# A change to a kernel

A Trainium2 kernel in raw Bass. Each change is traced through the code before it is run; then its result is given, and at the end why.

## The inputs

From the reference program:

~~~python
D_MODEL = 1024
BATCH = 1
SEQ = 256
DEPTH = 2
DIFF_HEADS = 4
DIFF_QK_DIM = 64
DIFF_V_DIM = 2 * DIFF_QK_DIM
DIFF_WIDTH = DIFF_HEADS * DIFF_V_DIM
MLA_HEADS = 8
MLA_NOPE_DIM = 64
MLA_ROPE_DIM = 32
MLA_V_DIM = 64
MLA_Q_RANK = 384
MLA_KV_RANK = 256
MLA_WIDTH = MLA_HEADS * MLA_V_DIM
MIX_WIDTH = DIFF_WIDTH + MLA_WIDTH
ROPE_THETA = 10000.0
IN_DQ = DIFF_HEADS * 2 * DIFF_QK_DIM
IN_DK = DIFF_HEADS * 2 * DIFF_QK_DIM
IN_DV = DIFF_WIDTH
IN_MQ = MLA_Q_RANK
IN_MKV = MLA_KV_RANK + MLA_ROPE_DIM
IN_WIDTH = IN_DQ + IN_DK + IN_DV + IN_MQ + IN_MKV
N_BUCKETS = 32
MAX_EXACT = 16
MAX_DISTANCE = 128
D_FF = 2816
N_EXPERTS = 8
TOP_K = 2
Q_BLOCK = 128
NORM_EPS = 1e-6
ADA_CHUNKS = 6
kernel_name = 'hybrid_diffattn_mla_moe_adaln'
~~~

The reference program's inputs, by name, type and shape:

~~~text
x: float32 [1, 256, 1024]
c: float32 [1, 1024]
positions: int32 [1, 256]
w_ada: float32 [2, 1024, 6144]
b_ada: float32 [2, 6144]
g_attn: float32 [2, 1024]
w_in: float32 [2, 1024, 2208]
diff_lambda: float32 [2, 4, 64]
diff_subln_g: float32 [2, 128]
rel_bias: float32 [32, 4]
mla_q_norm: float32 [2, 384]
w_uq: float32 [2, 384, 768]
mla_kv_norm: float32 [2, 256]
w_ukv: float32 [2, 256, 1024]
w_o: float32 [2, 1024, 1024]
g_ffn: float32 [2, 1024]
ffn_w1: float32 [1, 1024, 2816]
ffn_w3: float32 [1, 1024, 2816]
ffn_w2: float32 [1, 2816, 1024]
moe_router: float32 [1, 1024, 8]
moe_w1: float32 [1, 8, 1024, 2816]
moe_w3: float32 [1, 8, 1024, 2816]
moe_w2: float32 [1, 8, 2816, 1024]
g_final: float32 [1024]
~~~

## The kernel

This version passes the check below. Parts that the changes do not touch are left out, as marked.

~~~python
import math
from contextlib import ExitStack
import concourse.bass as bass
from concourse import mybir
F32 = mybir.dt.float32
F32R = mybir.dt.float32r
I32 = mybir.dt.int32
U32 = mybir.dt.uint32
ALU = mybir.AluOpType
ACT = mybir.ActivationFunctionType
AX = mybir.AxisListType
P = 128
D = 1024
SEQ = 256
TILES = SEQ // P
KC = D // P
DEPTH = 2
DIFF_HEADS = 4
MLA_HEADS = 8
QK = 64
ROPE = 32
HALF = ROPE // 2
MD = QK + ROPE
Q_RANK = 384
KV_RANK = 256
MKV = KV_RANK + ROPE
BUCKETS = 32
D_FF = 2816
FB = 256
BLOCKS = D_FF // FB
EXPERTS = 8
SLOTS = P
MAX_OVER = (2 * SEQ) // (SLOTS + 1)
MAX_PASS = EXPERTS + MAX_OVER
EPS = 1e-6
MASKED = -1e30
NB = 512
UNIT = 2048
RAW = 11
HIS = 3
THETA = 10000.0
LAM_INIT = [0.8 - 0.6 * math.exp(-0.3 * l) for l in range(DEPTH)]
THRESHOLDS = list(range(1, 17)) + [math.ceil(16 * 8 ** ((b - 16) / 16) - 1e-9) for b in range(17, BUCKETS)]
IN_GROUPS = [("mq", 1536, Q_RANK), ("mkv", 1920, MKV), ("dq", 0, 512), ("dk", 512, 512), ("dv", 1024, 512)]
def static_units():
    units = []
    def ada(l, g):
        units.extend((("ada", l, g, kh), UNIT, False) for kh in range(2))
# ... lines 49 to 52 left out
        for gi, (_, _, w) in enumerate(IN_GROUPS):
# ... lines 54 to 69 left out
def ffn_order():
    out = []
    for j in range(BLOCKS):
        out += [("A", j), ("B", j)] + ([("C", j - 1)] if j else [])
    return out + [("C", BLOCKS - 1)]
CONSTS = {}
# ... lines 76 to 79 left out
N_CONST = _at
COLS = {}
# ... lines 82 to 86 left out
N_COLS = _at
def build(nc, x_in, pos_in, pos_cols, consts_in, cols_in, b_ada, rel_bias, diff_lambda, g_final, w_static, w_moe, out):
    UN = static_units()
    N_STATIC = len(UN)
    unit_of = {name: n for n, (name, _, _) in enumerate(UN)}
    offset, at = [], 0
    for _, cols, _ in UN:
        offset.append(at)
        at += P * cols
    split_units = [n for n, u in enumerate(UN) if u[2]]
    split_of = {UN[n][0]: h for h, n in enumerate(split_units)}
    N_SPLIT = len(split_units)
    FFN = ffn_order()
    UPP = len(FFN)
    ffn_index = {name: r for r, name in enumerate(FFN)}
    assert UPP % RAW == 0 and UPP % HIS == 0
    with ExitStack() as ctx:
        top = [(nc.sbuf_base + 63) // 64 * 64]
        def at_offset(name, shape, dt, offset):
            return nc.alloc_sbuf_tensor_at(name, shape, dt, offset=offset).ap()
        def size(shape):
            n = 4
            for s in shape[1:]:
                n *= s
            return (n + 31) // 32 * 32
        def sb(name, shape, dt=F32):
            t = at_offset(name, shape, dt, top[0])
            top[0] += size(shape)
            return t
        raw_at = top[0]
        raw = sb("raw", [P, RAW, UNIT])
        w_lo = at_offset("w_lo", [P, RAW, UNIT], F32R, raw_at)
        w_hi = sb("w_hi", [P, HIS, UNIT], F32R)
        x = sb("x", [P, TILES, D])
        TH = sb("TH", [P, KC, SEQ], F32R)
        TL = sb("TL", [P, KC, SEQ], F32R)
# ... lines 123 to 127 left out
        cols = sb("cols", [P, N_COLS])
# ... lines 129 to 212 left out
        over = sb("over", [P, EXPERTS])
# ... lines 214 to 219 left out
        bank = [ctx.enter_context(nc.psum_tensor(f"bank{i}", [P, NB], F32)) for i in range(8)]
        bank = [b[:] for b in bank]
        ADA = bank[7]
        def const(name):
            return consts[:, CONSTS[name][0]:CONSTS[name][1]]
        def col(name):
            return cols[:, COLS[name][0]:COLS[name][1]]
# ... lines 227 to 232 left out
        def sem(name):
            return ctx.enter_context(nc.semaphore(name))
# ... lines 235 to 237 left out
        hi_ready, lo_ready, unit_done = sem("hi_ready"), sem("lo_ready"), sem("unit_done")
# ... lines 239 to 244 left out
        kn_done, acc_act, acc_dve = sem("kn_done"), sem("acc_act"), sem("acc_dve")
# ... lines 246 to 283 left out
        NS = len(steps)
        def n_keys(s):
            return P * (steps[s][2] + 1)
        def wait(eng, s, value):
            if not isinstance(value, int) or value > 0:
                eng.wait_ge(s, value)
        class Unit:
            def __init__(self, name, p=None):
                if p is None:
                    self.n = unit_of[name]
                    self.slot, self.cols = self.n % RAW, UN[self.n][1]
                    self.loaded = 16 * (self.n // RAW + 1)
                    self.done = self.n + 1
                    self.split = UN[self.n][2]
                    if self.split:
                        self.h = split_of[name]
                        self.hi_slot, self.ready = self.h % HIS, self.h + 1
                        self.hi_free = split_units[self.h - HIS] + 1 if self.h >= HIS else 0
                else:
                    r = name
                    n = N_STATIC + r
                    self.slot, self.cols, self.split = n % RAW, UNIT, True
                    self.loaded = p * (16 * UPP // RAW) + 16 * (n // RAW + 1)
                    self.done = p * UPP + (n + 1)
                    self.hi_slot = (N_SPLIT + r) % HIS
                    self.ready = p * UPP + (N_SPLIT + r + 1)
                    self.hi_free = p * UPP + (n + 1 - HIS)
        def act_hi(eng, u):
            eng.wait_ge(raw_loaded[u.slot], u.loaded)
            wait(eng, unit_done, u.hi_free)
            nc.scalar.activation(w_hi[:, u.hi_slot, 0:u.cols], raw[:, u.slot, 0:u.cols], ACT.Copy).then_inc(hi_ready, 1)
        def dve_lo(eng, u):
            eng.wait_ge(hi_ready, u.ready)
            nc.vector.tensor_tensor(w_lo[:, u.slot, 0:u.cols], raw[:, u.slot, 0:u.cols],
                                    w_hi[:, u.hi_slot, 0:u.cols].bitcast(F32), ALU.subtract).then_inc(lo_ready, 1)
        def split_unit(h):
            return Unit(UN[split_units[h]][0])
        def acc_last(group):
            kind, l, *n = group
            return Unit({"in": ("in", l, *n, 1), "uq": ("uq", l, *n), "v": ("ukv", l), "wo": ("wo", l, *n, 1)}[kind])
        H_WO = [split_of[("wo", l, 0, 0)] for l in range(DEPTH)]
        block = ctx.enter_context(nc.Block())
        @block.sync
        def _(sp):
            sp.dma_start(x[:], x_in.rearrange("o (t p) n -> p (o t) n", p=P)).then_inc(x_loaded, 16)
            for n, (name, c, _) in enumerate(UN):
                if name == ("A", 3):
                    sp.wait_ge(acc_dve, 2)
                    sp.dma_start(gate_a[:], b_ada[1:2, 2 * D:3 * D].broadcast_to([P, D])).then_inc(gate_a_row, 16)
                if name == ("wo", 1, 0, 0):
                    sp.wait_ge(ffn_added, 1)
                    sp.dma_start(gate_f[:], b_ada[1:2, 5 * D:6 * D].broadcast_to([P, D])).then_inc(gate_f_row, 16)
                wait(sp, unit_done, n - RAW + 1)
                sp.dma_start(raw[:, n % RAW, 0:c],
                             w_static[offset[n]:offset[n] + P * c].rearrange("(p c) -> p c", p=P)).then_inc(raw_loaded[n % RAW], 16)
            def expert_units(p, expert):
                for r in range(UPP):
                    n = N_STATIC + r
                    sp.wait_ge(unit_done, p * UPP + (n - RAW + 1))
                    sp.dma_start(raw[:, n % RAW, :], w_moe[bass.ds(expert, 1), r].rearrange("e p c -> p (e c)"))\
                        .then_inc(raw_loaded[n % RAW], 16)
            expert_units(0, 0)
            sp.wait_ge(tables, 1)
            n_pass = sp.value_load(pass_i[0:1, MAX_PASS + 1:MAX_PASS + 2], min_val=EXPERTS, max_val=MAX_PASS)
            with sp.Fori(1, n_pass) as p:
                expert = sp.value_load(pass_i[0:1, bass.ds(p, 1)], min_val=0, max_val=EXPERTS - 1)
                expert_units(p, expert)
            sp.wait_ge(acc_dve, 4)
            sp.dma_start(gate_a[:], g_final.unsqueeze(0).broadcast_to([P, D])).then_inc(gate_a_row, 16)
            for t in range(TILES):
                sp.wait_ge(final_ready, t + 1)
                sp.dma_start(out[0, t * P:(t + 1) * P, :], xn[:, t, :]).then_inc(stored, 16)
            sp.wait_ge(stored, 16 * TILES)
        @block.gpsimd
        def _(pool):
            nc.gpsimd.memset(neg_half[:], -0.5).then_inc(pool_step, 1)
            pool.wait_ge(pool_step, 1)
            done = 1
            for (kind, l), r in rms.items():
                parts = {"lat": [(0, 2, Q_RANK), (2, 4, KV_RANK)], "sub": [(0, 8, 2 * QK)]}.get(kind, [(0, 2, D)])
                pool.wait_ge(ssq_ready, r + 1)
                for a, b, width in parts:
                    nc.gpsimd.tensor_scalar(ms[:, r, a:b], ssq[:, r, a:b], 1.0 / width, EPS, ALU.mult, ALU.add).then_inc(pool_step, 1)
                    done += 1
                pool.wait_ge(pool_step, done)
                b = parts[-1][1]
                nc.gpsimd.tensor_tensor(rstd[:, r, 0:b], ms[:, r, 0:b], neg_half[:, 0:b], ALU.pow).then_inc(rstd_ready, 1)
        @block.scalar
        def _(act):
            act.dma_start(cols[:], cols_in).then_inc(small_loaded, 16)
            act.dma_start(consts[:], consts_in).then_inc(small_loaded, 16)
            act.dma_start(pos_i[:], pos_cols).then_inc(small_loaded, 16)
# ... lines 376 to 388 left out
            nc.scalar.activation(cos[:], ang_c[:], ACT.Sin).then_inc(trig, 1)
            def squares(event, parts):
                for i, (src, dst, c) in enumerate(parts):
                    ins = nc.scalar.activation(dst, src, ACT.Square, accum_out=ssq[:, rms[event], c:c + 1])
                ins.then_inc(ssq_ready, 1)
            def x_squares(event):
                squares(event, [(x[:, t, :], xn[:, t, :], t) for t in range(TILES)])
            def ada_partials(G):
                act.wait_ge(unit_done, Unit(("ada", *ada_groups[G], 1)).done)
                wait(act, ada_comb, G - 1)
                nc.scalar.activation(ada_p[:, G % 2, :], ADA, ACT.Copy).then_inc(ada_part, 1)
            def evac_split(fill, scale, shift):
                f, s = fill_of[fill], sfill_of[fill]
                act.wait_ge(filled, f + 1)
                wait(act, split_t, 2 * (s - 1))
                for i in range(len(scale)):
                    ins = nc.scalar.activation(h32[:, s % 2, i * SEQ:(i + 1) * SEQ], bank[4 + f % 3][:, i * SEQ:(i + 1) * SEQ],
                                               ACT.Identity, bias=shift[i] if shift else 0.0, scale=scale[i])
                ins.then_inc(evacuated, 1)
            def evac_copy(fill, dst, rows=P):
                f = fill_of[fill]
                act.wait_ge(filled, f + 1)
                nc.scalar.activation(dst, bank[4 + f % 3][0:rows, :], ACT.Copy).then_inc(evacuated, 1)
            def evac_h(kind, l):
                k = 2 * l + (kind == "f")
                base = 24 if kind == "f" else 0
                act.wait_ge(mod_ready, k + 1)
                for i in range(4):
                    c = [2 * i, 2 * i + 1]
                    evac_split((kind, l, i), [mod_a[:, k, j:j + 1] for j in c], [mod[:, l, base + j:base + j + 1] for j in c])
            def evac_acc(group, dst0, dst1, width, view=None):
                q = acc_of[group]
                if group[0] == "kn":
                    act.wait_ge(kn_done, group[1] + 1)
                else:
                    act.wait_ge(unit_done, acc_last(group).done)
                for t, dst in ((0, dst0), (1, dst1)):
                    src = bank[2 * (q % 2) + t][:, 0:width]
                    ins = nc.scalar.activation(dst, view(src) if view else src, ACT.Copy)
                ins.then_inc(acc_act, 1)
            def attention(l):
                def copy_pT(s):
                    S = NS * l + s
                    act.wait_ge(pT_filled, S + 1)
                    wait(act, pv_done, S - 1)
                    w = 2 * n_keys(s)
                    nc.scalar.activation(pT[s % 2][:, 0:w], bank[3 + s % 2][:, 0:w], ACT.Copy).then_inc(pT_ready, 1)
                first = 4 if l == 0 else 22
                n_ada = 8 if l == 0 else 2
                for s in range(NS + 1):
                    S = NS * l + s
                    if s >= 2 and s % 2 == 0 and s // 2 <= n_ada:
                        ada_partials(first + s // 2 - 1)
                    if s < NS:
                        act.wait_ge(soft, 2 * (S + 1))
                        n = n_keys(s)
                        for hh in range(2):
                            nc.scalar.activation(probs[:, s % 3, hh, 0:n], probs[:, s % 3, hh, 0:n], ACT.Exp,
                                                 bias=neg_max[:, s, hh:hh + 1], accum_out=psum_p[:, s, hh:hh + 1]).then_inc(exped, 1)
                    if s:
                        copy_pT(s - 1)
# ... lines 450 to 505 left out
            def silu_part(j, tiles, up, base_s):
                act.wait_ge(unit_done, up.done)
                wait(act, act_done, base_s + tiles * j)
                for t in range(tiles):
                    b = bank[4 + t] if tiles == 2 else bank[2 + j % 2]
                    nc.scalar.activation(silu[:, t, :], b[:, 0:FB], ACT.Silu).then_inc(silu_done, 1)
            def aT_hi_part(j, tiles, base_h):
                act.wait_ge(aT_filled, base_h + (j + 1))
                b = bank[6 if tiles == 2 else 4]
                w = 2 * P * tiles
                nc.scalar.activation(aT[tiles][0][:, j % 2, 0:w], b[:, 0:w], ACT.Copy).then_inc(aT_hi_ready, 1)
            layer_attention(0)
            h0 = split_of[("A", 0)]
# ... lines 519 to 533 left out
            def evac_gathered(base):
                for b in range(2):
                    act.wait_ge(gathered, base * 2 + (b + 1))
                    if b == 0:
                        wait(act, xg_split, base * 2)
                    for c in range(4 * b, 4 * b + 4):
                        ins = nc.scalar.activation(xg32[:, c, :], bank[5 + b][:, (c % 4) * P:(c % 4 + 1) * P], ACT.Identity,
                                                   bias=mod[:, 1, 24 + c:25 + c], scale=mod_a[:, 3, c:c + 1])
                    ins.then_inc(xg_evac, 1)
# ... lines 543 to 575 left out
        def _(dve):
            steps_done = [0]
            def link(ins):
                steps_done[0] += 1
                ins.then_inc(dve_step, 1)
                dve.wait_ge(dve_step, steps_done[0])
            def mark(ins):
                steps_done[0] += 1
                ins.then_inc(dve_step, 1)
                return steps_done[0]
# ... lines 586 to 624 left out
            def bias_steps():
                for b in range(BUCKETS - 1):
                    wait(dve, dve_step, last_far[b % 2])
                    link(nc.vector.tensor_scalar(far[:, b % 2, :], dist[:], float(THRESHOLDS[b]), None, ALU.is_ge))
                    for h in range(DIFF_HEADS):
                        dve.wait_ge(dve_step, last_bias[h])
                        last_bias[h] = mark(nc.vector.scalar_tensor_tensor(
                            bias[:, h, :], far[:, b % 2, :], rb_step[:, b, h:h + 1], bias[:, h, :], ALU.mult, ALU.add))
                    last_far[b % 2] = last_bias[-1]
                    yield
            bias_work = bias_steps()
            def bias_more(n):
                for _ in range(n):
                    next(bias_work, None)
# ... lines 639 to 653 left out
            def normalise_x(event):
                r = rms[event]
                dve.wait_ge(rstd_ready, r + 1)
                for t in range(TILES):
                    ins = nc.vector.tensor_scalar(xn[:, t, :], x[:, t, :], rstd[:, r, t:t + 1], None, ALU.mult)
                ins.then_inc(xn_ready, 1)
            def split_fill(fill, chunk, n):
                f, s = fill_of[fill], sfill_of[fill]
                dve.wait_ge(evacuated, f + 1)
                src = h32[:, s % 2, 0:n * SEQ]
                hi = TH[:, chunk:chunk + n, :].rearrange("p c t -> p (c t)")
                lo = TL[:, chunk:chunk + n, :].rearrange("p c t -> p (c t)")
                nc.vector.tensor_copy(hi, src).then_inc(split_t, 1)
                dve.wait_ge(split_t, 2 * s + 1)
                nc.vector.tensor_tensor(lo, src, hi.bitcast(F32), ALU.subtract).then_inc(split_t, 1)
# ... lines 669 to 673 left out
                def part(i):
                    v = rot[:, i, 0:n]
                    if len(shape) == 4:
                        return v.rearrange("p (t h i) -> p t h i", t=shape[1], h=shape[2])
                    return v.rearrange("p (t i) -> p t i", t=shape[1])
# ... lines 679 to 683 left out
            def attention(l):
                kinds = {}
                def take_o(s):
                    S = NS * l + s
                    kind, hp, t, m = steps[s]
                    b = bank[5 + s % 2]
                    dve.wait_ge(recip, S + 1)
                    if kind == "diff" and m == 1:
                        link(nc.vector.tensor_scalar(rec_lam[:, s, :], rec[:, s, :], neg_lam[:, l:l + 1], None, ALU.mult))
                    dve.wait_ge(pv_done, S + 1)
                    if kind == "mla":
                        dst = o[:, t, NB + hp * P:NB + (hp + 1) * P].rearrange("p (a d) -> p a d", a=2)
                        nc.vector.tensor_tensor(dst, b[:, 0:P].rearrange("p (a d) -> p a d", a=2),
                                                rec[:, s, :].unsqueeze(2).to_broadcast([P, 2, QK]), ALU.mult).then_inc(o_ready, 1)
                    elif m == 0:
                        dst = o[:, t, hp * 2 * P:(hp + 1) * 2 * P].rearrange("p (a d) -> p a d", a=2)
                        nc.vector.tensor_tensor(dst, b[:, 0:2 * P].rearrange("p (a d) -> p a d", a=2),
                                                rec[:, s, :].unsqueeze(2).to_broadcast([P, 2, P]), ALU.mult).then_inc(o_ready, 1)
                    else:
                        dve.wait_ge(o_ready, S)
                        for hh in range(2):
                            dst = o[:, t, (2 * hp + hh) * P:(2 * hp + hh + 1) * P]
                            ins = nc.vector.scalar_tensor_tensor(dst, b[:, hh * P:(hh + 1) * P], rec_lam[:, s, hh:hh + 1], dst, ALU.mult, ALU.add)
                        ins.then_inc(o_ready, 1)
                first = 4 if l == 0 else 22
                n_ada = 8 if l == 0 else 2
                for s in range(NS + 2):
                    S = NS * l + s
                    if s < NS:
                        kind, hp, t, m = steps[s]
                        n = n_keys(s)
                        b = bank[s % 3].rearrange("p (a k) -> p a k", a=2)[:, :, 0:n]
                        at = 0 if t == 0 else P
                        if kind == "diff":
                            add, scale = bias[:, 2 * hp:2 * hp + 2, at:at + n], QK ** -0.5
                        else:
                            add, scale = const("mask")[:, at:at + n].unsqueeze(1).to_broadcast([P, 2, n]), MD ** -0.5
                        dve.wait_ge(scored, S + 1)
                        if s >= 3:
                            dve.wait_ge(pT_filled, S - 2)
                        w = probs[:, s % 3, :, 0:n]
                        nc.vector.scalar_tensor_tensor(w, b, scale, add, ALU.mult, ALU.add).then_inc(soft, 1)
                        dve.wait_ge(soft, 2 * S + 1)
                        nc.vector.tensor_reduce(neg_max[:, s, :], w, AX.X, ALU.max, negate=True).then_inc(soft, 1)
                    if 1 <= s <= NS:
                        dve.wait_ge(exped, 2 * S)
                        nc.vector.reciprocal(rec[:, s - 1, :], psum_p[:, s - 1, :]).then_inc(recip, 1)
                    if s >= 2 and s % 2 == 0 and s // 2 <= n_ada:
                        ada_take(first + s // 2 - 1)
                    if s >= 2:
                        take_o(s - 2)
            def layer_attention(l):
# ... lines 736 to 786 left out
                for nh in range(2):
                    q = acc_of[("wo", l, nh)]
                    if nh == 1:
                        for i in range(2):
                            dve_lo(dve, split_unit(H_WO[l] + 4 + i) if l == 0 else Unit(i, 0))
                    dve.wait_ge(unit_done, acc_last(("wo", l, nh)).done)
                    cs = slice(nh * NB, (nh + 1) * NB)
                    wait(dve, acc_dve, 2 * l + nh)
                    gated_add(gate_a, [(2 * (q % 2) + t, t, cs) for t in range(TILES)]).then_inc(acc_dve, 1)
                if l == 0:
                    dve_lo(dve, split_unit(H_WO[l] + 6))
                normalise_x(("f", l))
                for i in range(4):
                    split_fill(("f", l, i), 2 * i, 2)
            def gated_add(gate, parts):
                scaled, added = [], []
                wait(dve, dve_step, steps_done[0])
                for i in range(len(parts) + 1):
                    if i < len(parts):
# ... lines 806 to 816 left out
            def act_part(j, tiles, base_s):
                for t in range(tiles):
                    dve.wait_ge(silu_done, base_s + (tiles * j + t + 1))
                    if t == 0:
                        wait(dve, aT_filled, (base_s if isinstance(base_s, int) else base_s - BLOCKS) + j)
                    b = bank[4 + t] if tiles == 2 else bank[2 + j % 2]
                    nc.vector.tensor_tensor(act_f[:, t, :], b[:, FB:2 * FB], silu[:, t, :], ALU.mult).then_inc(act_done, 1)
            def aT_lo_part(j, tiles, base_h):
                dve.wait_ge(aT_hi_ready, base_h + (j + 1))
                b = bank[6 if tiles == 2 else 4]
                w = 2 * P * tiles
                nc.vector.tensor_tensor(aT[tiles][1][:, j % 2, 0:w], b[:, 0:w], aT[tiles][0][:, j % 2, 0:w].bitcast(F32), ALU.subtract).then_inc(aT_lo_ready, 1)
            layer_attention(0)
            h0 = split_of[("A", 0)]
# ... lines 831 to 840 left out
            aT_lo_part(BLOCKS - 1, 2, 0)
            dve.wait_ge(unit_done, Unit(("C", BLOCKS - 1)).done)
            gated_add(gate_f, [(b, b // 2, slice((b % 2) * NB, (b % 2 + 1) * NB)) for b in range(4)]).then_inc(ffn_added, 1)
            layer_attention(1)
            dve.wait_ge(xn_ready, 8)
# ... lines 846 to 849 left out
            link(nc.vector.tensor_copy(router_hi[:], col("router")))
            nc.vector.tensor_tensor(router_lo[:], col("router"), router_hi[:].bitcast(F32), ALU.subtract).then_inc(xn_split, 1)
            dve.wait_ge(routed, 1)
            link(nc.vector.tensor_copy(rl[:].rearrange("p t e -> p (t e)"), bank[7][:, 0:TILES * EXPERTS]))
# ... lines 854 to 875 left out
            def build_slots(p):
                for t in range(TILES):
                    ins = nc.vector.tensor_scalar(slot_of[:, t, :], iota, pos_t[:, t, bass.ds(p, 1)], sel_t[:, t, bass.ds(p, 1)],
                                                  ALU.is_equal, ALU.mult)
                ins.then_inc(slots_built, 1)
# ... lines 881 to 891 left out
                def pick(dst, src):
                    link(nc.vector.tensor_tensor_reduce(out=junk8[:], in0=over_hot[:, i, :], in1=src, scale=1.0, scalar=0.0,
                                                        op0=ALU.mult, op1=ALU.add, accum_out=dst))
# ... lines 895 to 902 left out
            def split_gathered(base):
                dve.wait_ge(xg_evac, base * 2 + 2)
                nc.vector.tensor_copy(xg_hi[:], xg32[:]).then_inc(xg_split, 1)
                dve.wait_ge(xg_split, base * 2 + 1)
                nc.vector.tensor_tensor(xg_lo[:], xg32[:], xg_hi[:].bitcast(F32), ALU.subtract).then_inc(xg_split, 1)
            split_gathered(0)
            dve.wait_ge(tables, 1)
            n_pass = dve.value_load(pass_i[0:1, MAX_PASS + 1:MAX_PASS + 2], min_val=EXPERTS, max_val=MAX_PASS)
            with dve.Fori(0, n_pass) as p:
# ... lines 912 to 932 left out
                for b in range(2):
                    dve.wait_ge(y_hi_ready, p * 2 + (b + 1))
                    cs = slice(b * NB, (b + 1) * NB)
                    nc.vector.tensor_tensor(y_lo[:, cs], bank[b], y_hi[:, cs].bitcast(F32), ALU.subtract).then_inc(y_lo_ready, 1)
                for i in range(4):
                    t, cs = i // 2, slice((i % 2) * NB, (i % 2 + 1) * NB)
# ... lines 939 to 944 left out
                nc.vector.tensor_tensor(x[:, t, :], x[:, t, :], moe_out[:, t, :], ALU.add).then_inc(moe_in_x, 1)
            r = rms[("final", 1)]
            dve.wait_ge(rstd_ready, r + 1)
            dve.wait_ge(gate_a_row, 48)
            for t in range(TILES):
                nc.vector.scalar_tensor_tensor(xn[:, t, :], x[:, t, :], rstd[:, r, t:t + 1], gate_a[:], ALU.mult, ALU.mult).then_inc(final_ready, 1)
        @block.tensor
        def _(pe):
            def products(dst, first, last, hi, lo, u, cs):
                wh, wl = w_hi[:, u.hi_slot, cs], w_lo[:, u.slot, cs]
                nc.tensor.matmul(dst, hi, wh, start=first, stop=False)
                nc.tensor.matmul(dst, hi, wl, start=False, stop=False)
                return nc.tensor.matmul(dst, lo, wh, start=False, stop=last)
            def chunk(c, t):
                ts = slice(t * P, (t + 1) * P)
                return TH[:, c, ts], TL[:, c, ts]
            def ada_unit(G, kh):
                l, g = ada_groups[G]
                u = Unit(("ada", l, g, kh))
                pe.wait_ge(raw_loaded[u.slot], u.loaded)
                if kh == 0:
                    wait(pe, ada_used, G)
                for k in range(4):
                    ins = nc.tensor.matmul(ADA[32 * k:32 * k + 32, :], cond_rep[:, 4 * kh + k, :], raw[:, u.slot, k * NB:(k + 1) * NB],
                                           start=(kh == 0), stop=(kh == 1), tile_position=(0, 32 * k))
                ins.then_inc(unit_done, 1)
            def ada_combine(G):
                l, g = ada_groups[G]
                pe.wait_ge(ada_part, G + 1)
                if g in (4, 5, 10, 11):
                    ins = nc.tensor.matmul(ADA, const("selrow"), ada_p[:, G % 2, :], start=True, stop=True)
                else:
                    for c in range(4):
                        ins = nc.tensor.matmul(ADA[:, c:c + 1], ada_p[:, G % 2, c * P:(c + 1) * P], const("selrow")[:, 0:1], start=True, stop=True)
                ins.then_inc(ada_comb, 1)
            def fill(name, blocks, need=None):
                f = fill_of[name]
                wait(pe, evacuated, f - 2)
                for i, (src, rows) in enumerate(blocks):
                    ins = nc.tensor.transpose(bank[4 + f % 3][0:rows, i * P:(i + 1) * P], src, ident)
                ins.then_inc(filled, 1)
            def fill_tokens(kind, l, src, chunks):
                for i in range((chunks + 1) // 2):
                    cs = [c for c in (2 * i, 2 * i + 1) if c < chunks]
                    fill((kind, l, i), [(src(t, c), P) for c in cs for t in range(TILES)])
            def acc_group(group, units, chunks_of, width, col_of=None):
                q = acc_of[group]
                if q >= 2:
                    s, v = acc_free[q - 2]
                    pe.wait_ge(s, v)
                for i, u in enumerate(units):
                    pe.wait_ge(lo_ready, u.ready)
                    cks = chunks_of[i]
                    for k, c in enumerate(cks):
                        for t in range(TILES):
                            hi, lo = chunk(c, t)
                            off = col_of(k) if col_of else k * width
                            ins = products(bank[2 * (q % 2) + t][:, 0:width], i == 0 and k == 0, i == len(units) - 1 and k == len(cks) - 1,
                                           hi, lo, u, slice(off, off + width))
                    yield i, ins
            def run_group(group, units, chunks_of, width):
                for i, ins in acc_group(group, units, chunks_of, width):
                    ins.then_inc(unit_done, 1)
            def attention(l):
                def score(s):
                    S = NS * l + s
                    kind, hp, t, m = steps[s]
                    n = n_keys(s)
                    if s >= 3:
                        pe.wait_ge(soft, 2 * (S - 3) + 1)
                    for hh in range(2):
                        dst = bank[s % 3][:, hh * SEQ:hh * SEQ + n]
                        if kind == "diff":
                            rows = slice(QK * m, QK * (m + 1))
                            q_, k_ = dT[rows, 0, hp, :], dT[rows, 1, hp, :]
                        else:
                            q_, k_ = mT[0:MD, 0, hp, :], mT[0:MD, 1, hp, :]
                        ins = nc.tensor.matmul(dst, q_[:, hh * SEQ + t * P:hh * SEQ + (t + 1) * P], k_[:, hh * SEQ:hh * SEQ + n],
                                               start=True, stop=True)
                    ins.then_inc(scored, 1)
                def transpose_probs(s):
                    S = NS * l + s
                    pe.wait_ge(exped, 2 * (S + 1))
                    if s >= 2:
                        pe.wait_ge(pT_ready, S - 1)
                    kb = n_keys(s) // P
                    for hh in range(2):
                        for k in range(kb):
                            i = hh * kb + k
                            ins = nc.tensor.transpose(bank[3 + s % 2][:, i * P:(i + 1) * P], probs[:, s % 3, hh, k * P:(k + 1) * P], ident)
                    ins.then_inc(pT_filled, 1)
                def values(s):
                    S = NS * l + s
                    kind, hp, t, m = steps[s]
                    pe.wait_ge(pT_ready, S + 1)
                    if s >= 2:
                        pe.wait_ge(o_ready, S - 1)
                    kb = n_keys(s) // P
                    dvw = P if kind == "diff" else QK
                    v = dv if kind == "diff" else vm
                    for hh in range(2):
                        h = 2 * hp + hh
                        for k in range(kb):
                            i = hh * kb + k
                            ins = nc.tensor.matmul(bank[5 + s % 2][:, hh * dvw:(hh + 1) * dvw], pT[s % 2][:, i * P:(i + 1) * P],
                                                   v[:, k, h * dvw:(h + 1) * dvw], start=(k == 0), stop=(k == kb - 1))
                    ins.then_inc(pv_done, 1)
                first = 4 if l == 0 else 22
                n_ada = 8 if l == 0 else 2
                pe.wait_ge(acc_act, acc_free[acc_of[("v", l)]][1])
                pe.wait_ge(evacuated, fill_of[("mT", l, 1, 3)] + 1)
                for s in range(NS + 2):
                    if s < NS:
                        score(s)
                    if s >= 2 and s % 2 == 0 and s // 2 <= n_ada:
                        ada_combine(first + s // 2 - 1)
                    if 1 <= s <= NS:
                        transpose_probs(s - 1)
                    if s >= 2:
                        values(s - 2)
                    if s < 2 * n_ada:
                        G = first + s // 2
                        ada_unit(G, s % 2)
            def layer_attention(l):
# ... lines 1069 to 1078 left out
                    for hp in range(2):
                        fill(("dT", l, qk, hp), [(src[:, t, (2 * hp + hh) * P:(2 * hp + hh + 1) * P], P) for hh in range(2) for t in range(TILES)])
                pe.wait_ge(split_t, 2 * (sfill_of[("ckv", l, 0)] + 1))
                for u in range(2):
                    run_group(("uq", l, u), [Unit(("uq", l, u))], [range(3)], 384)
                u = Unit(("ukv", l))
                for n, name in enumerate(("kn", "v")):
                    q = acc_of[(name, l)]
                    pe.wait_ge(*acc_free[q - 2])
                    pe.wait_ge(lo_ready, u.ready)
                    for k in range(2):
                        for t in range(TILES):
                            hi, lo = chunk(4 + k, t)
                            off = k * D + n * NB
                            ins = products(bank[2 * (q % 2) + t], k == 0, k == 1, hi, lo, u, slice(off, off + NB))
                    ins.then_inc(kn_done if n == 0 else unit_done, 1)
                pe.wait_ge(roped, l + 1)
                for qk in range(2):
                    for hp in range(4):
                        def src(t, h):
                            return qfull[:, t, h * MD:(h + 1) * MD] if qk == 0 else kfull[:, t, h, :]
                        fill(("mT", l, qk, hp), [(src(t, 2 * hp + hh), MD) for hh in range(2) for t in range(TILES)])
                attention(l)
                pe.wait_ge(o_ready, NS * (l + 1))
                pe.wait_ge(xn_ready, rms[("sub", l)] + 1)
                fill_tokens("o", l, lambda t, c: o[:, t, c * P:(c + 1) * P], KC)
                pe.wait_ge(split_t, 2 * (sfill_of[("o", l, 3)] + 1))
                for nh in range(2):
                    run_group(("wo", l, nh), [Unit(("wo", l, nh, kh)) for kh in range(2)], [range(4), range(4, 8)], NB)
                pe.wait_ge(xn_ready, rms[("f", l)] + 1)
                fill_tokens("f", l, lambda t, c: xn[:, t, c * P:(c + 1) * P], KC)
                pe.wait_ge(split_t, 2 * (sfill_of[("f", l, 3)] + 1))
            def up_half(j, kh, tiles, u, stationary, base_s):
                pe.wait_ge(lo_ready, u.ready)
                if kh == 0:
                    wait(pe, act_done, base_s + (2 * j if tiles == 2 else j - 1))
                for k in range(4):
                    for t in range(tiles):
                        hi, lo = stationary(4 * kh + k, t)
                        b = bank[4 + t] if tiles == 2 else bank[2 + j % 2]
                        ins = products(b, kh == 0 and k == 0, kh == 1 and k == 3, hi, lo, u, slice(k * NB, (k + 1) * NB))
                ins.then_inc(unit_done, 1)
            def transpose_act(j, tiles, base_s, base_h):
                pe.wait_ge(act_done, base_s + tiles * (j + 1))
                wait(pe, aT_lo_ready, base_h + j)
                b = bank[6 if tiles == 2 else 4]
                for c in range(2):
                    for t in range(tiles):
                        i = c * tiles + t
                        ins = nc.tensor.transpose(b[:, i * P:(i + 1) * P], act_f[:, t, c * P:(c + 1) * P], ident)
                ins.then_inc(aT_filled, 1)
            def down(j, tiles, u, base_h):
                pe.wait_ge(aT_lo_ready, base_h + (j + 1))
                pe.wait_ge(lo_ready, u.ready)
                for c in range(2):
                    for t in range(tiles):
                        i = c * tiles + t
                        hi, lo = aT[tiles][0][:, j % 2, i * P:(i + 1) * P], aT[tiles][1][:, j % 2, i * P:(i + 1) * P]
                        for half in range(2):
                            ins = products(bank[2 * t + half], j == 0 and c == 0, j == BLOCKS - 1 and c == 1, hi, lo, u,
                                           slice(c * D + half * NB, c * D + (half + 1) * NB))
                ins.then_inc(unit_done, 1)
            pe.wait_ge(cond_ready, 1)
            for G in range(4):
                for kh in range(2):
                    ada_unit(G, kh)
                ada_combine(G)
            layer_attention(0)
            pe.wait_ge(acc_dve, 2)
            for j in range(BLOCKS):
                up_half(j, 0, 2, Unit(("A", j)), chunk, 0)
# ... lines 1150 to 1174 left out
            nc.tensor.matmul(bank[7][:, 0:8], const("before"), sel[0], start=True, stop=True)
            nc.tensor.matmul(bank[7][:, 8:16], const("before"), sel[1], start=True, stop=False)
            nc.tensor.matmul(bank[7][:, 8:16], ones[:], sel[0], start=False, stop=True)
            nc.tensor.matmul(bank[7][:, 16:24], ones[:], sel[0], start=True, stop=False)
            nc.tensor.matmul(bank[7][:, 16:24], ones[:], sel[1], start=False, stop=True).then_inc(placed_ps, 1)
            def gather(base):
                pe.wait_ge(slots_built, base + 1)
                for b in range(2):
                    for c in range(4 * b, 4 * b + 4):
                        dst = bank[5 + b][:, (c % 4) * P:(c % 4 + 1) * P]
                        n = 0
                        for t in range(TILES):
                            for part in (xn_hi, xn_lo):
                                ins = nc.tensor.matmul(dst, part[:, t, c * P:(c + 1) * P], slot_of[:, t, :], start=(n == 0), stop=(n == 3))
                                n += 1
                    ins.then_inc(gathered, 1)
            def slots_chunk(c, t):
                return xg_hi[:, c, :], xg_lo[:, c, :]
# ... lines 1193 to 1195 left out
            with pe.Fori(0, n_pass) as p:
# ... lines 1197 to 1218 left out
                for i in range(4):
                    t, cs = i // 2, slice((i % 2) * NB, (i % 2 + 1) * NB)
                    nc.tensor.matmul(bank[4 + i], token_of[:, t * P:(t + 1) * P], y_hi[:, cs], start=True, stop=False)
                    nc.tensor.matmul(bank[4 + i], token_of[:, t * P:(t + 1) * P], y_lo[:, cs], start=False, stop=True).then_inc(scattered, 1)
                pe.wait_ge(moe_added, p * 4 + 4)
def _chunks(w, width):
    k, n = w.shape
    return w.reshape(k // P, P, n).transpose(1, 0, 2).reshape(P, -1)
def _ffn_units(w1, w3, w2, np):
    out = []
    for kind, j in ffn_order():
        if kind == "C":
            out.append(_chunks(w2[j * FB:(j + 1) * FB], D))
        else:
            rows = slice(0, D // 2) if kind == "A" else slice(D // 2, D)
            cs = slice(j * FB, (j + 1) * FB)
            out.append(_chunks(np.concatenate([w1[rows, cs], w3[rows, cs]], axis=1), NB))
    return out
# ... lines 1237 to 1240 left out
    parts = []
    for name, _, _ in static_units():
# ... lines 1243 to 1263 left out
    def columns(v):
        return v.reshape(-1, P).T
    cols = np.concatenate([columns(f["g_attn"]), columns(f["g_ffn"]), columns(f["b_ada"]), columns(f["mla_q_norm"]),
                           columns(f["mla_kv_norm"]), columns(f["diff_subln_g"]), columns(f["c"]),
                           _chunks(f["moe_router"][0], EXPERTS)], axis=1)
# ... lines 1269 to 1283 left out
def kernel(**inputs):
# ... lines 1285 to 1290 left out
    for name, a in _pack({k: _np.asarray(v) for k, v in inputs.items()}, _np).items():
        arrays[f"in_{name}"] = a
        args.append(nc.dram_tensor(f"in_{name}", a.shape, _mybir.dt.from_np(a.dtype), kind="ExternalInput").ap())
    out = nc.dram_tensor("out", (1, SEQ, D), F32, kind="ExternalOutput").ap()
# ... lines 1295 to 1297 left out
~~~

## The check

Each version is built for the chip and then run in the instruction-level simulator with its race detector on. The run must end, and the outputs must be finite and agree with the reference within bounds. A version can fail by a data race, a semaphore race, a deadlock, NaN or inf, wrong values, a read of memory that it has not written, or a refusal by the build. The simulator fills memory that was never written with NaN and refuses most reads of bytes that still belong to an earlier tile. The race detector takes semaphore waits and drains, with what follows from them, as order. Queue order serves between TensorE's matmuls and transposes, except in the row-tile case below; on another engine it does not order a compute instruction's write after an earlier compute instruction's read, whatever the distance. It also counts as data races, when nothing orders them, two engines on one PSUM bank and 32-partition quadrant, reads included; two matmuls from different row tiles of one tiling mode into one bank and quadrant; and two Pool instructions in which different Q7 cores both read or both write the same 16 partitions, the cores being counted from each operand's start partition. A wait on an engine's compute instruction covers its earlier compute instructions. Most reads of SBUF or PSUM bytes last written under another tensor's name are refused, padding included.

## Change 1, to the kernel above

~~~diff
--- before.py
+++ after.py
@@ -96,6 +96,10 @@
     split_units = [n for n, u in enumerate(UN) if u[2]]
     split_of = {UN[n][0]: h for h, n in enumerate(split_units)}
     N_SPLIT = len(split_units)
+    done_of, at = [], 0
+    for _, _, split in UN:
+        at += 2 if split else 1
+        done_of.append(at)
     FFN = ffn_order()
     UPP = len(FFN)
     ffn_index = {name: r for r, name in enumerate(FFN)}
@@ -293,29 +297,42 @@
                     self.n = unit_of[name]
                     self.slot, self.cols = self.n % RAW, UN[self.n][1]
                     self.loaded = 16 * (self.n // RAW + 1)
-                    self.done = self.n + 1
-                    self.split = UN[self.n][2]
-                    if self.split:
-                        self.h = split_of[name]
-                        self.hi_slot, self.ready = self.h % HIS, self.h + 1
-                        self.hi_free = split_units[self.h - HIS] + 1 if self.h >= HIS else 0
+                    self.done = done_of[self.n]
+                    if UN[self.n][2]:
+                        h = split_of[name]
+                        self.hi_slot = h % HIS
+                        self.part_done = (self.done - 1, self.done)
+                        self.ready = (2 * h + 1, 2 * h + 2)
+                        before = done_of[split_units[h - HIS]] if h >= HIS else 0
+                        self.hi_free = (before - 1, before)
                 else:
                     r = name
                     n = N_STATIC + r
-                    self.slot, self.cols, self.split = n % RAW, UNIT, True
+                    self.slot, self.cols = n % RAW, UNIT
                     self.loaded = p * (16 * UPP // RAW) + 16 * (n // RAW + 1)
-                    self.done = p * UPP + (n + 1)
-                    self.hi_slot = (N_SPLIT + r) % HIS
-                    self.ready = p * UPP + (N_SPLIT + r + 1)
-                    self.hi_free = p * UPP + (n + 1 - HIS)
+                    self.done = p * (2 * UPP) + (done_of[-1] + 2 * (r + 1))
+                    self.part_done = (self.done - 1, self.done)
+                    h = N_SPLIT + r
+                    self.hi_slot = h % HIS
+                    self.ready = (p * (2 * UPP) + (2 * h + 1), p * (2 * UPP) + (2 * h + 2))
+                    self.hi_free = (self.done - 2 * HIS - 1, self.done - 2 * HIS)
+                cut = 2 * self.cols // 3 if p is None and name[0] == "uq" else self.cols // 2
+                self.cut = cut
+                self.parts = [(slice(a, b), slice(part * UNIT // 2, part * UNIT // 2 + b - a))
+                              for part, (a, b) in enumerate(((0, cut), (cut, self.cols)))]
+            def hi_cols(self, cs):
+                shift = UNIT // 2 - self.cut if cs.start >= self.cut else 0
+                return slice(cs.start + shift, cs.stop + shift)
         def act_hi(eng, u):
             eng.wait_ge(raw_loaded[u.slot], u.loaded)
-            wait(eng, unit_done, u.hi_free)
-            nc.scalar.activation(w_hi[:, u.hi_slot, 0:u.cols], raw[:, u.slot, 0:u.cols], ACT.Copy).then_inc(hi_ready, 1)
+            for part, (cs, hs) in enumerate(u.parts):
+                wait(eng, unit_done, u.hi_free[part])
+                nc.scalar.activation(w_hi[:, u.hi_slot, hs], raw[:, u.slot, cs], ACT.Copy).then_inc(hi_ready, 1)
         def dve_lo(eng, u):
-            eng.wait_ge(hi_ready, u.ready)
-            nc.vector.tensor_tensor(w_lo[:, u.slot, 0:u.cols], raw[:, u.slot, 0:u.cols],
-                                    w_hi[:, u.hi_slot, 0:u.cols].bitcast(F32), ALU.subtract).then_inc(lo_ready, 1)
+            for part, (cs, hs) in enumerate(u.parts):
+                eng.wait_ge(hi_ready, u.ready[part])
+                nc.vector.tensor_tensor(w_lo[:, u.slot, cs], raw[:, u.slot, cs],
+                                        w_hi[:, u.hi_slot, hs].bitcast(F32), ALU.subtract).then_inc(lo_ready, 1)
         def split_unit(h):
             return Unit(UN[split_units[h]][0])
         def acc_last(group):
@@ -333,13 +350,17 @@
                 if name == ("wo", 1, 0, 0):
                     sp.wait_ge(ffn_added, 1)
                     sp.dma_start(gate_f[:], b_ada[1:2, 5 * D:6 * D].broadcast_to([P, D])).then_inc(gate_f_row, 16)
-                wait(sp, unit_done, n - RAW + 1)
+                if n >= RAW:
+                    sp.wait_ge(unit_done, done_of[n - RAW])
                 sp.dma_start(raw[:, n % RAW, 0:c],
                              w_static[offset[n]:offset[n] + P * c].rearrange("(p c) -> p c", p=P)).then_inc(raw_loaded[n % RAW], 16)
             def expert_units(p, expert):
                 for r in range(UPP):
                     n = N_STATIC + r
-                    sp.wait_ge(unit_done, p * UPP + (n - RAW + 1))
+                    if r >= RAW:
+                        sp.wait_ge(unit_done, Unit(r - RAW, p).done)
+                    else:
+                        sp.wait_ge(unit_done, p * (2 * UPP) + (done_of[-1] + 2 * (r + 1 - RAW)))
                     sp.dma_start(raw[:, n % RAW, :], w_moe[bass.ds(expert, 1), r].rearrange("e p c -> p (e c)"))\
                         .then_inc(raw_loaded[n % RAW], 16)
             expert_units(0, 0)
@@ -951,7 +972,7 @@
         @block.tensor
         def _(pe):
             def products(dst, first, last, hi, lo, u, cs):
-                wh, wl = w_hi[:, u.hi_slot, cs], w_lo[:, u.slot, cs]
+                wh, wl = w_hi[:, u.hi_slot, u.hi_cols(cs)], w_lo[:, u.slot, cs]
                 nc.tensor.matmul(dst, hi, wh, start=first, stop=False)
                 nc.tensor.matmul(dst, hi, wl, start=False, stop=False)
                 return nc.tensor.matmul(dst, lo, wh, start=False, stop=last)
@@ -987,24 +1008,22 @@
                 for i in range((chunks + 1) // 2):
                     cs = [c for c in (2 * i, 2 * i + 1) if c < chunks]
                     fill((kind, l, i), [(src(t, c), P) for c in cs for t in range(TILES)])
-            def acc_group(group, units, chunks_of, width, col_of=None):
+            def run_group(group, units, chunks_of, width):
                 q = acc_of[group]
                 if q >= 2:
                     s, v = acc_free[q - 2]
                     pe.wait_ge(s, v)
                 for i, u in enumerate(units):
-                    pe.wait_ge(lo_ready, u.ready)
                     cks = chunks_of[i]
                     for k, c in enumerate(cks):
+                        if k in (0, 2):
+                            pe.wait_ge(lo_ready, u.ready[k // 2])
                         for t in range(TILES):
                             hi, lo = chunk(c, t)
-                            off = col_of(k) if col_of else k * width
                             ins = products(bank[2 * (q % 2) + t][:, 0:width], i == 0 and k == 0, i == len(units) - 1 and k == len(cks) - 1,
-                                           hi, lo, u, slice(off, off + width))
-                    yield i, ins
-            def run_group(group, units, chunks_of, width):
-                for i, ins in acc_group(group, units, chunks_of, width):
-                    ins.then_inc(unit_done, 1)
+                                           hi, lo, u, slice(k * width, (k + 1) * width))
+                        if k in (1, len(cks) - 1):
+                            ins.then_inc(unit_done, 1)
             def attention(l):
                 def score(s):
                     S = NS * l + s
@@ -1085,13 +1104,16 @@
                 for n, name in enumerate(("kn", "v")):
                     q = acc_of[(name, l)]
                     pe.wait_ge(*acc_free[q - 2])
-                    pe.wait_ge(lo_ready, u.ready)
                     for k in range(2):
+                        pe.wait_ge(lo_ready, u.ready[k])
                         for t in range(TILES):
                             hi, lo = chunk(4 + k, t)
                             off = k * D + n * NB
                             ins = products(bank[2 * (q % 2) + t], k == 0, k == 1, hi, lo, u, slice(off, off + NB))
-                    ins.then_inc(kn_done if n == 0 else unit_done, 1)
+                        if n == 1:
+                            ins.then_inc(unit_done, 1)
+                    if n == 0:
+                        ins.then_inc(kn_done, 1)
                 pe.wait_ge(roped, l + 1)
                 for qk in range(2):
                     for hp in range(4):
@@ -1109,15 +1131,17 @@
                 fill_tokens("f", l, lambda t, c: xn[:, t, c * P:(c + 1) * P], KC)
                 pe.wait_ge(split_t, 2 * (sfill_of[("f", l, 3)] + 1))
             def up_half(j, kh, tiles, u, stationary, base_s):
-                pe.wait_ge(lo_ready, u.ready)
                 if kh == 0:
                     wait(pe, act_done, base_s + (2 * j if tiles == 2 else j - 1))
                 for k in range(4):
+                    if k in (0, 2):
+                        pe.wait_ge(lo_ready, u.ready[k // 2])
                     for t in range(tiles):
                         hi, lo = stationary(4 * kh + k, t)
                         b = bank[4 + t] if tiles == 2 else bank[2 + j % 2]
                         ins = products(b, kh == 0 and k == 0, kh == 1 and k == 3, hi, lo, u, slice(k * NB, (k + 1) * NB))
-                ins.then_inc(unit_done, 1)
+                    if k in (1, 3):
+                        ins.then_inc(unit_done, 1)
             def transpose_act(j, tiles, base_s, base_h):
                 pe.wait_ge(act_done, base_s + tiles * (j + 1))
                 wait(pe, aT_lo_ready, base_h + j)
@@ -1129,15 +1153,15 @@
                 ins.then_inc(aT_filled, 1)
             def down(j, tiles, u, base_h):
                 pe.wait_ge(aT_lo_ready, base_h + (j + 1))
-                pe.wait_ge(lo_ready, u.ready)
                 for c in range(2):
+                    pe.wait_ge(lo_ready, u.ready[c])
                     for t in range(tiles):
                         i = c * tiles + t
                         hi, lo = aT[tiles][0][:, j % 2, i * P:(i + 1) * P], aT[tiles][1][:, j % 2, i * P:(i + 1) * P]
                         for half in range(2):
                             ins = products(bank[2 * t + half], j == 0 and c == 0, j == BLOCKS - 1 and c == 1, hi, lo, u,
                                            slice(c * D + half * NB, c * D + (half + 1) * NB))
-                ins.then_inc(unit_done, 1)
+                    ins.then_inc(unit_done, 1)
             pe.wait_ge(cond_ready, 1)
             for G in range(4):
                 for kh in range(2):
~~~

### Trace

1. The hunks in order.
- `done_of`: cumulative `unit_done` count, 2 per split unit and 1 otherwise. It reuses `at` after `offset` is finished.
- `Unit`: `done`, `ready`, `hi_free`, `cut`, `parts`, `hi_cols`. These touch slots of `w_hi` and counts of `unit_done`, `hi_ready`, `lo_ready`.
- `act_hi`, `dve_lo`: two instructions per unit, over `raw`, `w_hi`, `w_lo`.
- sync: the static wait becomes `done_of[n - RAW]`, and `expert_units` gets two formulas.
- `products`: `w_hi` columns through `hi_cols`.
- `acc_group` is folded into `run_group`; kn/v, `up_half` and `down` wait and increment per half.

2. Do the column maps agree?
- mq has 4*384 = 1536 columns, so cut is 768 and the parts are 0:768 to hi 0:768 and 768:1536 to hi 1024:1792. `hi_cols` at k=2 starts at 768, shift 256, giving 1024:1408, which matches.
- mkv: 1152 columns, cut 576, second part at hi 1024:1600; k=3 starts at 864, shift 448, giving 1312:1600.
- uq: 1152 columns, cut 2*1152//3 = 768; k=2 maps 768:1152 to 1024:1408.
- Full units have cut 1024 and shift 0.

No matmul slice straddles the cut, and no first part exceeds 1024, so the halves are disjoint. For an expert unit `name[0]` on an integer is avoided by `p is None and`.

3. Do the counts of increments match? `run_group` with 4 chunks increments at k=1 and k=3; with 3 chunks at k=1 and k=2. The ukv unit increments `unit_done` at k=0 and k=1 of n=1 only, while n=0 increments `kn_done` once. `up_half` increments at k 1 and 3, `down` once per c. An ada unit increments once. So each split unit gives 2, as `done_of` says. For `hi_ready` and `lo_ready`, split unit h=0 has (1, 2), h=5 has (11, 12); two instructions each increment by one. These agree.

4. Is a half of a `w_hi` slot overwritten early? For h=3, `before = done_of[split_units[0]]`, and part 0 waits for `before - 1`, the increment after the first half's matmuls. In ukv the first half is also read by kn, which PE issues earlier; matmuls complete in program order by the Trainium skill's TensorE page, so the n=1 increment covers it. For h<3 the values are -1 and 0, and `wait` drops them. For experts `self.done - 2 * HIS` needs the three preceding units to be split: for r=0 at p=0 they are three wo units, as PE runs the four wo units last in layer 1. That closes it.

5. Does `dve_lo` overwrite bytes that ACT still reads? `w_lo` lies at `raw_at`, over `raw`. DVE part 0 writes columns 0:cut after `hi_ready` of part 0; ACT's part 1 reads columns from cut on. Disjoint columns, and part 1 has its own wait.

6. The raw ring on the sync queue, static part: `sp.wait_ge(unit_done, done_of[n - RAW])` names exactly the unit that last used slot n % 11. Correct for any mix of ada and split units.

7. The expert part, r < 11, p = 0: the wait is for `done_of[-1] + 2 * (r + 1 - RAW)`. This counts back 2 per unit. Are the last static units all split? `static_units` is partly left out, but its order must be PE's order, because `done` is a position in PE's increments. The printed PE code of layer 1 runs: uq 0 and uq 1, ukv, then in `attention(1)` `first = 22`, `n_ada = 2`, with `if s < 2 * n_ada: ada_unit(G, s % 2)` for s = 0..3, so four ada units, then four wo units. No static unit's use is printed after those; `dve_lo` goes from the wo units straight to `Unit(i, 0)`. That is 2+1+4+4 = 11, the whole ring.

8. Let E = `done_of[-1]`. Counting back with real weights:
- wo units take 8: the last ada unit is done at E-8.
- ada units at E-11, E-10, E-9, E-8.
- ukv at E-12, uq 1 at E-14, uq 0 at E-16.

What the loads wait for, against what they need:
- r=0, slot of uq 0: waits E-20, needs E-16.
- r=1, uq 1: waits E-18, needs E-14.
- r=2, ukv: waits E-16, needs E-12.
- r=3, 4, 5 (first three ada units): wait E-14, E-12, E-10, need E-11, E-10, E-9.
- r=6 (fourth ada unit): waits E-8, needs E-8. From there on they agree.

The removed wait `n - RAW + 1` was exact, since each unit counted one.

9. Does an earlier wait on the same queue supply the missing order? The last static load, n = N_STATIC-1, waited for `done_of[N_STATIC - 12]`, the unit before uq 0, done at E-18. So at r=0 the sync engine has only learnt E-18, and E-20 is met already. The waits for `acc_dve` and `ffn_added` come earlier and concern layer 0. Nothing makes r=0 wait for uq 0.

10. Consequence: `sp.dma_start(raw[:, n % RAW, :], w_moe[...])` writes all 2048 columns of uq 0's slot while PE still has to read `w_lo[:, u.slot, cs]` there, and possibly while ACT and DVE split it. After E-18 PE still has uq 0's products to run. Likewise r=1 writes uq 1's slot at E-18, before uq 0 has even finished. The DMA and these reads are ordered by no semaphore. The slot's `raw_loaded` count can also be fed by two loads at once, as the sync queue does not wait for uq 0's split; a wait there could then be met by mixed increments. That is a possible second fault, but the overwritten bytes are the direct one.

11. The remaining formula: for r >= 11, `Unit(r - RAW, p).done` = p*2*UPP + E + 2*(r-10), exact, as all expert units are split. For p >= 1 and r < 11 the preceding 11 units are experts, weight 2 each, so the formula is right there. Only the entry from static to expert units is off. `loaded` is untouched. `acc_last(...).done` and `silu_part`'s `up.done` use the final half's count. Removal of `acc_group` concerns printed callers only.

12. Weighing: the column maps, halves of `w_hi` and counts hold. The waits at r = 0..5 in pass 0 are too low by 4, 4, 4, 3, 2 and 1 because four ada units count one each. The forecast is a data race between the expert-weight DMA and the reads of uq 0's slot in layer 1, unordered on every schedule. Wrong values or a semaphore race would follow from the same lines and rank below.

Verdict before the run: it fails with a data race (chance of passing: 4 in 100).

### Result

The version failed with a data race.

~~~text
RaceCondition: Single-core race (core 0)
WRITE(raw_49) without proper synchronization with prior op WRITE(raw_49) that updates raw_loaded5 to 160, but this WRITE only waited on raw_loaded5 >= 144. Both are SDMA packets (numbered per (queue, engine) ring, over the whole run, in the order their producers registered them): prior is packets on HWDGE queue of SP (qSPDynamicHW) engines 0,1,2,3,4,5,6,7,8,9,10,11,12,13,14,15 (#106 on engine 0); current is packets on HWDGE queue of SP (qSPDynamicHW) engines 0,1,2,3,4,5,6,7,8,9,10,11,12,13,14,15 (#118 on engine 0): same ring (engine 0), but no packet from #106 up to (not including) #118 carrie [cut]
Prior Instruction I-348 :  SP DMACopy wait:S[unit_done]>=144 out=[dt.float32@raw_49_set+10240:[[22528, 128], [1, 1152]]] in=[dt.float32@in_w_static_set+26312704:[[1152, 128], [1, 1152]]] queue=qSPDynamicHW mode=Copy oob_is_err=True cce_op=AluOpType.bypass single_packet=False ant_dge_precooked=True  update:S[raw_loaded5]+=16
Current Instruction I-372 :  SP DMACopy wait:S[unit_done]>=162 out=[dt.float32@raw_49_set+10240:[[22528, 128], [1, 2048]]] in=[dt.float32@in_w_moe_set:[[2048, 128], [1, 2048]]] queue=qSPDynamicHW mode=Copy oob_is_err=True cce_op=AluOpType.bypass single_packet=False ant_dge_precooked=True  update:S[raw_loaded5]+=16
~~~

## Trying a fix

Step 8 already found this fault: its r=0 entry waits E-20, printed as `unit_done>=162`, so E is 182, while uq 0 needs 166. The message's prior load, the 1152-column one with `unit_done>=144`, is uq 0's into slot 5, bringing `raw_loaded5` to 160.

~~~diff
--- before.py
+++ after.py
@@ -360,4 +360,6 @@
                     if r >= RAW:
                         sp.wait_ge(unit_done, Unit(r - RAW, p).done)
+                    elif isinstance(p, int):
+                        sp.wait_ge(unit_done, done_of[n - RAW])
                     else:
                         sp.wait_ge(unit_done, p * (2 * UPP) + (done_of[-1] + 2 * (r + 1 - RAW)))
~~~

In pass 0 the first eleven expert loads now wait for the exact count of the static unit that last used their slot: 166, 168, 170, 171 and so on. Later passes follow expert units of weight two, so their formula stays. No load waits for more than its own slot's last use, so no new deadlock is expected. The remaining risk is a use in left-out lines that still counts one per unit, hidden until now. Chance of passing: 88 in 100.

The patched version passed the check.

The run confirms that exact counts for the first eleven expert loads close the race, and the check finds no second fault behind it; the patched version was not run on a chip. The patch cures the fault and gives up no part of the change: each load waits only for its own slot's last use. That this unit is uq 0 leans on the left-out `static_units`, and its 1152 columns agree.

## Why change 1 failed

A slot may be reloaded only after its last unit's cumulative `unit_done`. The change came to weigh split units two and ada units one, and its formula weighed all as two; `n - RAW + 1` was exact before. The Trainium skill's DMA page leaves writes of two DMAs on one queue unordered, so a chip could be harmed: by the code, expert weights can land before the slot's unit is used.

The trace in hindsight. The forecast was right. Steps 7 to 9 decided it, and they hold: four ada units in the ring of 11 make the wait too low, and the previous static load does not make up the difference. The reported pair is load against load in the slot; step 10 named the load against PE's reads first and the double feeding of `raw_loaded` second. Both come from the same wait, and the patched version passes with neither. Step 7 leans on left-out `static_units`; the 1152-column load, 11 units before the first expert unit, agrees with it.

To carry over. When units of a ring come to increment a semaphore by different amounts, recompute each slot-reuse wait from the cumulative counts, above all where one formula reaches back across a boundary into units of another weight.
